# A change to a kernel

A Trainium2 kernel in raw Bass. Each change is traced through the code before it is run; then its result is given, and at the end why.

## The inputs

From the reference program:

~~~python
D_MODEL = 1024
BATCH = 1
SEQ = 512
DEPTH = 1
PLE_DIM = 256
MLA_HEADS = 4
QK_NOPE_DIM = 128
QK_ROPE_DIM = 64
QK_HEAD_DIM = QK_NOPE_DIM + QK_ROPE_DIM
V_HEAD_DIM = 128
Q_LORA_RANK = 256
KV_LORA_RANK = 128
ROPE_THETA = 10000.0
MLA_WIDTH = MLA_HEADS * V_HEAD_DIM
Q_BLOCK = 128
MLSTM_HEADS = 4
MLSTM_HEAD_DIM = 128
MLSTM_WIDTH = MLSTM_HEADS * MLSTM_HEAD_DIM
CONV_WIDTH = 4
CHUNK = 64
D_MIX = MLA_WIDTH + MLSTM_WIDTH
IN_SIZES = (Q_LORA_RANK, KV_LORA_RANK, QK_ROPE_DIM, MLSTM_WIDTH, MLSTM_WIDTH, MLSTM_WIDTH, MLSTM_WIDTH, MLSTM_HEADS, MLSTM_HEADS)
D_IN = sum(IN_SIZES)
D_FF = ((8 * D_MODEL + 3 * 256 - 1) // (3 * 256)) * 256
EPS = 1e-6
DIFF_HEADS = 4
DIFF_HEAD_DIM = 64
DIFF_WIDTH = DIFF_HEADS * 2 * DIFF_HEAD_DIM
FOX_HEADS = 8
FOX_HEAD_DIM = 64
FOX_WIDTH = FOX_HEADS * FOX_HEAD_DIM
MIX_WIDTH = DIFF_WIDTH + FOX_WIDTH
IN_COLS = 3 * DIFF_WIDTH + 3 * FOX_WIDTH + FOX_HEADS
D_FF_2 = 4 * D_MODEL
N_BUCKETS = 32
MAX_DISTANCE = 128
NEG = -1e30
def setup_inputs(seed=0):
    out = dict(first_inputs(seed))
    for name, value in second_inputs(seed + 1).items():
        if name != "x":
            out[name + "_2"] = value
    return out
def setup_inputs(seed=0):
    import zlib
    import numpy as np
    out = dict(_drawn_inputs(seed))
    spreads = {}
    factors = {'q_norm': 4.841,
     'kv_norm': 2.756,
     'conv_b': 14.835,
     'gate_bias_i': 200.0,
     'b_f_2': 48.032,
     'lam_q1_2': 200.0,
     'lam_k1_2': 4.229,
     'lam_q2_2': 120.336,
     'lam_k2_2': 21.592,
     'subln_g_2': 2.743,
     'mlstm_norm': 5.226}
    for name, (base, spread) in spreads.items():
        noise = np.random.default_rng([zlib.crc32(name.encode()), seed]).standard_normal(out[name].shape)
        drawn = base * np.exp(spread * noise) if base else spread * noise
        out[name] = __import__('jax').numpy.asarray(drawn.astype(out[name].dtype))
    for name, factor in factors.items():
        out[name] = (out[name] * factor).astype(out[name].dtype)
    return out
~~~

## The kernel

This version passes the check below. Parts that the changes do not touch are left out, as marked.

~~~python
import math
from contextlib import ExitStack
import numpy as np
import concourse.bass as bass
from concourse import mybir
F32 = mybir.dt.float32
F32R = mybir.dt.float32r
I32 = mybir.dt.int32
ALU = mybir.AluOpType
ACT = mybir.ActivationFunctionType
AXIS_X = mybir.AxisListType.X
P = 128
S = 512
ST = S // P
D = 1024
KD = D // P
EPS = 1e-6
NEG = -1e30
Q_RANK, KV_RANK, ROPE, NOPE, MLA_V, MLA_H = 256, 128, 64, 128, 128, 4
ML_H, ML_D, ML_W, TAPS = 4, 128, 512, 4
FF1 = 2816
KF1 = FF1 // P
PLE = 256
C_KV, C_ROPE = Q_RANK, Q_RANK + KV_RANK
C_MQ = C_ROPE + ROPE
C_MK, C_MV, C_MO, C_MI = (C_MQ + n * ML_W for n in (1, 2, 3, 4))
C_MF = C_MI + ML_H
MLA_SCALE = float(np.float32((NOPE + ROPE) ** -0.5))
ML_SCALE = float(np.float32(ML_D ** -0.5))
GATE_F_ROW = 32
DF_H, DF_D, FX_H, FX_D = 4, 64, 8, 64
W2 = 512
FF2 = 4096
HALF2 = FF2 // P // 2
LAMBDA_INIT = 0.8 - 0.6 * math.exp(-0.3 * 0)
DF_SCALE = DF_D ** -0.5
FX_SCALE = FX_D ** -0.5
BUCKETS, MAX_DISTANCE = 32, 128
BIAS_W = 3 * P
DOWN = 2.0 ** -32
CLAMP = 2.0 ** 58
OVERFLOWS = 2.0 ** 28.5
SLAB = 8
PHASES = [("mv", 4), ("gates1", 1), ("mq", 4), ("mk", 4), ("mo0", 1), ("mo1", 1), ("mo2", 1), ("mo3", 1),
          ("cq0", 1), ("cq1", 1), ("ckv", 1), ("kpe", 1), ("uqpe", 1), ("ukv", 1),
          ("uq", 1), ("out1", KD), ("glu", 2 * KF1), ("down1", 3 * KD), ("proj", 2), ("ple", KD),
          ("dv", 4), ("dq0", 1), ("dk0", 1), ("dq1", 1), ("dk1", 1), ("dq2", 1), ("dk2", 1), ("dq3", 1), ("dk3", 1),
          ("fq0", 1), ("fk0", 1), ("fq1", 1), ("fk1", 1), ("gates2", 1), ("fv", 4),
          ("fq2", 1), ("fk2", 1), ("fq3", 1), ("fk3", 1), ("out2", KD),
          ("up_0", HALF2), ("down_0", 2 * KD), ("up_1", HALF2), ("down_1", 2 * KD)]
GROUP = 4
SLAB0, NSLABS = {}, 0
for _name, _n in PHASES:
    SLAB0[_name] = NSLABS
    NSLABS += _n
COLS, NCOLS = {}, 0
for _name, _n in [("attn_pre_norm", 8), ("attn_post_norm", 8), ("ffn_pre_norm", 8), ("ffn_post_norm", 8),
                  ("ln_attn_pre_2", 8), ("ln_attn_post_2", 8), ("ln_mlp_pre_2", 8), ("ln_mlp_post_2", 8),
                  ("q_norm", 2), ("kv_norm", 1), ("mlstm_norm", 4), ("subln", 1), ("conv_w", 32), ("conv_b", 8),
                  ("gate_bias", 2), ("b_f_2", 1), ("lam", 4), ("eps", 1), ("eps_down", 1), ("one", 1),
                  ("inv_freq", 1), ("sign", 1), ("half_pi", 1)]:
    COLS[_name] = NCOLS
    NCOLS += _n
NORMS = ([("attn_pre", KD, KD - 1)] + [(f"ml{h}", 1, 0) for h in range(ML_H - 1)] + [("cq", 2, 0), ("ckv", 1, 0), ("ml3", 1, 0)]
         + [("attn_post", KD, KD + 1), ("ffn_pre", KD, KD - 1), ("ffn_post", KD, KD + 1), ("pre_2", KD, KD - 1)]
         + [(f"df{h}", 1, 0) for h in range(DF_H)]
         + [("post_2", KD, KD + 1), ("mlp_pre_2", KD, KD - 1), ("mlp_post_2", KD, KD + 1)])
NORM_NO, SQ0, ADD0 = {}, {}, {}
_sq = _add = 0
for _n, (_name, _t, _a) in enumerate(NORMS):
    NORM_NO[_name], SQ0[_name], ADD0[_name] = _n, _sq, _add
    _sq += _t
    _add += _a
ADDS = {name: a for name, _, a in NORMS}
SPLITS = ([f"mv{t}" for t in range(ST)] + [f"mq{h}" for h in range(4)] + [f"mk{h}" for h in range(4)] + ["r"]
          + ["cq0", "cq1", "ckv", "kpe0", "kpe1", "qpe0", "qpe1"] + [f"v{t}" for t in range(ST)]
          + [f"kn{h}" for h in range(4)] + [f"qn{h}" for h in range(4)] + ["p0", "p1"]
          + [f"dv{t}" for t in range(ST)] + ["dq0", "dk0"] + [f"bias{h}" for h in range(4)]
          + ["dq1", "dk1", "dq2", "dk2", "dq3", "dk3", "fq0", "fk0", "fq1", "fk1"]
          + [f"fv{t}" for t in range(ST)] + ["ncum", "fq2", "fk2", "fq3", "fk3"])
SPLIT_NO = {name: n for n, name in enumerate(SPLITS)}
ATTN = ["ml", "mla", "df", "fx"]
HEADS = {"ml": ML_H, "mla": MLA_H, "df": DF_H, "fx": FX_H}
PER_UNIT = {"ml": (2, 1), "mla": (1, 1), "df": (2, 2), "fx": (1, 1)}
FILLS = {"ml": {0: "mo2", 1: "mo3", 17: "cq0", 18: "cq1", 19: "ckv", 20: "kpe"},
         "mla": {0: "qn1", 2: "qn2", 4: "qn3"},
         "df": {0: "dk1", 1: "dq2", 2: "dk2", 3: "dq3", 4: "dk3", 5: "fq0", 6: "fk0", 8: "fq1", 9: "fk1"},
         "fx": {0: "fq2", 1: "fk2", 2: "fq3", 3: "fk3"}}
PROJECTED = ["dq0", "dk0", "dq1", "dk1", "dq2", "dk2", "dq3", "dk3", "fq0", "fk0", "fq1", "fk1", "fq2", "fk2", "fq3", "fk3"]
SCORE0, EXP0, UNIT0, HEAD0 = {}, {}, {}, {}
_s = _e = _u = _h = 0
for _name in ATTN:
    SCORE0[_name], EXP0[_name], UNIT0[_name], HEAD0[_name] = _s, _e, _u, _h
    _s += HEADS[_name] * ST * PER_UNIT[_name][0]
    _e += HEADS[_name] * ST * PER_UNIT[_name][1]
    _u += HEADS[_name] * ST
    _h += HEADS[_name]
NEXP = _e
LAG_EXP, LAG_NORM, LAG_T, LAG_LO, LAG_PV = 1, 2, 3, 4, 5
LAG_HEAD = LAG_PV + ST
LAG_TAIL = {"ml": LAG_PV + 1, "mla": LAG_PV + 1, "df": LAG_HEAD + 2, "fx": LAG_PV + 1}
PAIR_START, PAIR_COLS = (0, 3 * P), 11 * P
MIX_HI, MIX_LO, SET = 0, 8, 16
QH, QL, KH, KL, VH, VL, ROWS_HI, ROWS_LO, SEL, BIAS = (SET + n for n in (0, 4, 8, 12, 16, 20, 24, 25, 26, 24))
A_QPE_H, A_QPE_L, A_KH, A_KL, A_KPE_H, A_KPE_L, A_VH, A_VL = (SET + n for n in (8, 10, 12, 16, 20, 21, 22, 26))
ARENA = SET + 30
PROB, MO, TMP, SSUM, SQ, RSTD, NTILES = 0, 4, 8, 10, 11, 13, 14
RANK_SQ = (PROB + 3, SQ + 1, MO + 2)
POS, TURNS = MO, MO + 1
SIN, COS = POS, TURNS
PT_BANKS, STAT_BANK = (3, 4), 7
SCORE_BANKS = {"ml": (0, 1, 2, 6), "mla": (0, 1, 2), "df": (0, 1, 2, 6), "fx": (0, 1, 2)}
CTX_BANKS = {"ml": (5,), "mla": (5, 6), "df": (5,), "fx": (5, 6)}
def at(n, it, per):
    return it * per + n
def at_head(a, step, lag):
    h = (step - lag) // ST
    return h if step >= lag and (step - lag) % ST == 0 and h < HEADS[a] - (a == "ml") else None
def first_turn(it):
    return isinstance(it, int) and it == 0
def plan_psum(sem):
    uses, freed = {}, {}
    def use(key, bank, full, free, turns=1, step=0):
        uses[key] = (bank, freed.get(bank), full)
        freed[bank] = (free[0], free[1] + (turns - 1) * step)
    def slab(name, n=0):
        return (sem.slab_used, SLAB0[name] + n + 1)
    def split(name):
        return (sem.operand_lo, SPLIT_NO[name] + 1)
    def stat(name, used, value, bank_of=STAT_BANK):
        n = NORM_NO[name]
        use(("stat", name), bank_of, (sem.stat_ready, n + 1), (sem.root_done, n + 1))
        use(("spread", name), bank_of, (sem.spread_ready, n + 1), (used, value))
    def fill(key):
        if key[:2] == "qn":
            filled = slab("uq") if key == "qn3" else (sem.operand_filled, int(key[2]))
            use(key, STAT_BANK, filled, split(key))
        elif key[:2] == "mo":
            use(key, STAT_BANK, slab(key), (sem.gate_in, int(key[2]) + 1))
        else:
            use(key, STAT_BANK, slab(key), (sem.projected, PROJECTED.index(key) + 1))
    def attention(a, tail=None):
        per, _ = PER_UNIT[a]
        for step in range(HEADS[a] * ST + LAG_TAIL[a]):
            if tail and at_head(a, step, LAG_HEAD + 1) is not None:
                h = at_head(a, step, LAG_HEAD + 1)
                stat(f"{a}{h}", sem.head_normed, tail + h)
            if step in FILLS[a] and step < HEADS[a] * ST:
                fill(FILLS[a][step])
        for u in range(HEADS[a] * ST):
            for j in range(per):
                n = SCORE0[a] + per * u + j
# ... lines 153 to 215 left out
    for t in range(ST):
        use(f"fv{t}", t + 3, slab("fv", 3), split(f"fv{t}"))
# ... lines 218 to 236 left out
class Semaphores:
    def __init__(self, new):
        self.slab_hi = new("slab_hi")
        self.slab_lo = new("slab_lo")
# ... lines 241 to 270 left out
        self.operand_hi = new("operand_hi")
        self.operand_lo = new("operand_lo")
# ... lines 273 to 318 left out
        self.forget_cum = new("forget_cum")
# ... lines 320 to 327 left out
def build(nc, xT, pT_in, pos_in, cols_in, square_in, onehot_in, relb_in, stream, out):
    scratch = nc.dram_tensor("bias_rows", [DF_H, S], F32, kind="Internal").ap()
    with ExitStack() as ctx:
# ... lines 331 to 334 left out
        arena = sb("arena", [P, ARENA, S], F32R)
        tiles = sb("tiles", [P, NTILES, S], F32)
# ... lines 337 to 355 left out
        def t(n):
            return tiles[:, n]
        def ar(n):
            return arena[:, n]
        def col(name, n=0):
            return cols[:, COLS[name] + n:COLS[name] + n + 1]
        sem = Semaphores(lambda name: ctx.enter_context(nc.semaphore(name)))
# ... lines 363 to 369 left out
        onehot, rel_bias, bias_rows = tiles[0:BUCKETS, PROB], tiles[0:BUCKETS, PROB + 1, 0:DF_H], tiles[64:64 + DF_H, PROB + 2]
        def bias_tile(part, h):
            flat = arena[:, BIAS:BIAS + 6].rearrange("p t n -> p (t n)")
# ... lines 373 to 395 left out
        def conv_tile(n):
            return tiles[:, MO + n % 2]
        def conv_input(n):
            return tiles[:, MO + 2 + n % 2]
# ... lines 400 to 403 left out
        def _(sp):
# ... lines 405 to 410 left out
            with sp.Fori(1, NSLABS // 2) as it:
                for n in range(2):
                    sp.wait_ge(sem.slab_lo, it * 2 + (n - 1))
                    load(it * 2 + n, n)
            for n in range(NSLABS // 2 * 2, NSLABS):
                sp.wait_ge(sem.slab_lo, n - 1)
# ... lines 417 to 422 left out
        def _(pool):
# ... lines 424 to 445 left out
            pool.dma_start(tiles[:, MO:MO + DF_H, 0:BIAS_W], skewed).then_inc(sem.bias_loaded, 16)
# ... lines 447 to 450 left out
        def _(pe):
# ... lines 452 to 462 left out
            def arrived(name, n=0, it=0, step=0):
                s = SLAB0[name] + n
                pe.wait_ge(sem.slab_lo, at(s + 1, it, step))
# ... lines 466 to 468 left out
            def pair(hi, lo, rows=slice(0, P), cols_=slice(0, S)):
                return arena[rows, hi, cols_], arena[rows, lo, cols_]
# ... lines 471 to 528 left out
            def attention(a, score, values, tail, fill=projection):
                units = HEADS[a] * ST
                for step in range(units + LAG_TAIL[a]):
# ... lines 532 to 561 left out
                    if 0 <= v < units:
# ... lines 563 to 565 left out
                        src = PROB + prob_slot(a, v)
                        for j in range(i + 1):
                            last = pe.transpose(o[:, j * P:(j + 1) * P], tiles[:, src, j * P:(j + 1) * P], ident)
# ... lines 569 to 592 left out
            for n in range(2):
                for i in range(ST):
                    c = (n * ST + i) * ML_H
                    last = pe.transpose(o[:, c:c + ML_H], tiles[0:ML_H, TMP + n, i * P:(i + 1) * P], square[0:ML_H, 0, 0:ML_H])
            last.then_inc(sem.gate_cols_ready, 1)
            def ml_score(n, h, i):
                w = (i + 1) * P
                o = claim(("score", "ml", n, 0))
                if i == 0:
                    pe.wait_ge(sem.operand_lo, SPLIT_NO["r"] + 1)
                if n == 0:
                    pe.wait_ge(sem.sel_set, 1)
                sel = arena[0:ML_H, SEL + h // 4, (h % 4) * P:(h % 4 + 1) * P]
                pe.matmul(o[:, 0:w], sel, arena[0:ML_H, ROWS_HI, 0:w], start=True, stop=False)
                pe.matmul(o[:, 0:w], sel, arena[0:ML_H, ROWS_LO, 0:w], start=False, stop=False)
# ... lines 608 to 618 left out
            pe.wait_ge(sem.operand_lo, SPLIT_NO["cq1"] + 1)
# ... lines 620 to 623 left out
            pe.wait_ge(sem.operand_lo, SPLIT_NO["ckv"] + 1)
# ... lines 625 to 635 left out
            def mla_score(n, h, i):
                w = (i + 1) * P
                o = claim(("score", "mla", n, 0))
                if i == 0:
                    pe.wait_ge(sem.operand_lo, SPLIT_NO[f"qn{h}"] + 1)
                rows = slice((h % 2) * ROPE, (h % 2 + 1) * ROPE)
                three(o[:, 0:w], pair(QH + h, QL + h, cols_=slice(i * P, w)), pair(A_KH + h, A_KL + h, cols_=slice(0, w)), True, False)
                three(o[:, 0:w], pair(A_QPE_H + h // 2, A_QPE_L + h // 2, rows, slice(i * P, w)),
                      pair(A_KPE_H, A_KPE_L, rows, slice(0, w)), False, False)
# ... lines 645 to 698 left out
            pe.wait_ge(sem.operand_lo, SPLIT_NO["p1"] + 1)
# ... lines 700 to 723 left out
            def df_score(n, h, i):
                w = (i + 1) * P
                if n == 0:
                    pe.wait_ge(sem.operand_lo, SPLIT_NO["bias3"] + 1)
                if i == 0:
                    pe.wait_ge(sem.operand_lo, SPLIT_NO[f"dk{h}"] + 1)
                near = min(w, BIAS_W)
                for j in range(2):
                    rows = slice(j * DF_D, (j + 1) * DF_D)
                    o = claim(("score", "df", n, j))
                    three(o[:, 0:w], pair(QH + h, QL + h, rows, slice(i * P, w)), pair(KH + h, KL + h, rows, slice(0, w)), True, False)
# ... lines 735 to 741 left out
            tokens("fv", "fv")
            def fx_score(n, h, i):
                w = (i + 1) * P
                o = claim(("score", "fx", n, 0))
                if n == 0:
                    pe.wait_ge(sem.operand_lo, SPLIT_NO["ncum"] + 1)
                if i == 0:
                    pe.wait_ge(sem.operand_lo, SPLIT_NO[f"fk{h // 2}"] + 1)
                rows = slice((h % 2) * FX_D, (h % 2 + 1) * FX_D)
                three(o[:, 0:w], pair(QH + h // 2, QL + h // 2, rows, slice(i * P, w)),
                      pair(KH + h // 2, KL + h // 2, rows, slice(0, w)), True, False)
                sel = arena[0:FX_H, SEL + h // 4, (h % 4) * P:(h % 4 + 1) * P]
                pe.matmul(o[:, 0:w], sel, arena[0:FX_H, ROWS_HI, 0:w], start=False, stop=False)
                pe.matmul(o[:, 0:w], sel, arena[0:FX_H, ROWS_LO, 0:w], start=False, stop=False)
# ... lines 756 to 800 left out
        def _(act):
            def slab_hi(s, it=0, step=0):
                s += 1
                if isinstance(it, int) and at(s, it, step) >= NSLABS:
                    return
                act.wait_ge(slab_loaded[s % 2], at((s // 2 + 1) * 16, it, step // 2 * 16))
                if s >= 2:
                    act.wait_ge(sem.slab_used, at(s - 1, it, step))
                nc.scalar.activation(w_hi[:, s % 2], raw[:, s % 2], ACT.Copy).then_inc(sem.slab_hi, 1)
            def operand_hi(name, dst, src, scale=1.0):
                nc.scalar.activation(dst, src, ACT.Copy, scale=scale).then_inc(sem.operand_hi, 1)
# ... lines 812 to 826 left out
            def pre_hi(r, ready, s, norm=None, gain=None, also=None):
                for k in range(KD):
# ... lines 829 to 834 left out
                    if k % 2:
                        slab_hi(s + k // 2)
# ... lines 837 to 840 left out
            def tokens_hi(name, dst, norm=None):
                if norm:
                    act.wait_ge(sem.rstd_done, NORM_NO[norm] + 1)
                for i in range(ST):
                    operand_hi(None, ar(dst + i), full(act, f"{name}{i}")[:, :], rstds[:, NORM_NO[norm], i:i + 1] if norm else 1.0)
            def attention(a, softmax, head, filled=None):
# ... lines 847 to 849 left out
                for step in range(units + LAG_TAIL[a]):
# ... lines 851 to 866 left out
                    if step in FILLS[a] and a != "mla":
                        slab_hi(SLAB0[FILLS[a][step]])
                    head(step)
            def softmax_exp(a):
                def run(n, h, i, j):
# ... lines 872 to 875 left out
                    nc.scalar.activation(tiles[:, PROB + exp_slot(a, n, j), 0:w], o[:, 0:w], ACT.Exp, bias=negmax[:, e:e + 1],
# ... lines 877 to 879 left out
            slab_hi(-1)
# ... lines 881 to 883 left out
            slab_hi(SLAB0["gates1"])
            tokens_hi("mv", VH, "attn_pre")
            rows_of_factors("attn_pre")
            slab_hi(SLAB0["mq"])
            act.wait_ge(sem.gate_abs, 1)
            e_row, l_row = tiles[0:ML_H, PROB + 1], tiles[0:ML_H, PROB + 2]
# ... lines 890 to 893 left out
            def convolved(n):
# ... lines 895 to 899 left out
                operand_hi(f"{name}{h}", ar((QH if n < 4 else KH) + h), acc, 1.0 if n < 4 else ML_SCALE)
            for n in range(8):
                name, h = ("mq", "mk")[n // 4], n % 4
                slab_hi(SLAB0["mq"] + n + 1)
                if n >= 2:
                    act.wait_ge(sem.operand_lo, SPLIT_NO["mq0"] + n - 1)
# ... lines 906 to 911 left out
            slab_hi(SLAB0["mo1"])
            act.wait_ge(sem.r_done, 1)
            operand_hi("r", arena[0:ML_H, ROWS_HI], tiles[0:ML_H, PROB])
# ... lines 915 to 919 left out
            def ml_filled(key):
                if key[:2] == "cq":
# ... lines 922 to 929 left out
                    nc.scalar.activation(t(RANK_SQ[n]), t(PROB + n), ACT.Square).then_inc(sem.sq_done, 1)
# ... lines 931 to 934 left out
            def ml_exp(n, h, i, j):
# ... lines 936 to 939 left out
                nc.scalar.activation(tiles[:, PROB + exp_slot("ml", n, 0), 0:w], o[:, 0:w], ACT.Exp,
# ... lines 941 to 961 left out
            slab_hi(SLAB0["uqpe"])
            act.wait_ge(sem.head_normed, ML_H - 1)
            act.wait_ge(sem.rank_copied, 3)
            nc.scalar.activation(t(RANK_SQ[2]), t(PROB + 2), ACT.Square).then_inc(sem.sq_done, 1)
# ... lines 966 to 968 left out
            for n, name in enumerate(("cq0", "cq1", "ckv")):
                act.wait_ge(sem.rank_scaled, n + 1)
                operand_hi(name, u_hi[:, n], t(PROB + n))
            act.wait_ge(sem.rope_added, 1)
            for n in range(2):
                operand_hi(f"kpe{n}", arena[n * ROPE:(n + 1) * ROPE, A_KPE_H], tiles[0:ROPE, TMP])
            root("ml3", P)
            slab_hi(SLAB0["ukv"])
            for n in range(2):
                act.wait_ge(sem.rope_added, 2 + n)
                operand_hi(f"qpe{n}", ar(A_QPE_H + n), t(TMP), MLA_SCALE)
            tokens_hi("v", A_VH)
            for h in range(MLA_H):
                operand_hi(f"kn{h}", ar(A_KH + h), full(act, f"kn{h}")[:, :])
            def mla_filled(key):
                operand_hi(key, ar(QH + int(key[2])), full(act, key)[:, :], MLA_SCALE)
                if key == "qn3":
                    slab_hi(SLAB0["uq"])
            mla_filled("qn0")
            def plain_head(a, rows):
                def run(step):
# ... lines 990 to 993 left out
                    if h is not None:
                        r, tile = rows(h)
                        nc.scalar.activation(arena[r, MIX_HI + tile], full(act, ("ctx", a, h))[r, :], ACT.Copy).then_inc(sem.mix_hi, 1)
                return run
            attention("mla", softmax_exp("mla"), plain_head("mla", lambda h: (slice(0, P), h)), mla_filled)
            def copy_and_square(name, norm, slabs, it):
                for i in range(2):
                    for n in range(slabs):
                        slab_hi(SLAB0[name] + slabs * i + n, it, 2 * slabs)
# ... lines 1003 to 1007 left out
                    nc.scalar.activation(tiles[:, m], o[:, :], ACT.Copy).then_inc(sem.out_copied, 1)
# ... lines 1009 to 1012 left out
            root("attn_post", D)
            pre_hi(1, lambda k: act.wait_ge(sem.h_done, k + 1), SLAB0["glu"], "ffn_pre", "ffn_pre_norm")
            def glu(it):
                for i in range(4):
                    if not isinstance(it, int) or 4 * it + i > GROUP + 2:
                        slab_hi(SLAB0["glu"] + i, it, 4)
                    m = i // 2
                    if i % 2 == 0:
                        act.wait_ge(sem.gate_scaled, at(m + 1, it, 2))
                        nc.scalar.activation(t(TMP + m), t(TMP + m), ACT.Silu).then_inc(sem.silu_done, 1)
                    else:
                        act.wait_ge(sem.hidden_scaled, at(m + 1, it, 2))
                        nc.scalar.activation(arena[:, at(m, it, 2)], t(SQ + m), ACT.Copy).then_inc(sem.hidden_hi, 1)
                        if first_turn(it):
                            slab_hi(SLAB0["glu"] + GROUP + 1 + m)
            rows_of_factors("ffn_pre")
            slab_hi(SLAB0["glu"] + GROUP)
            glu(0)
            glu(1)
            with act.Fori(2, KF1 // 2) as it:
                glu(it)
            nc.scalar.activation(root_table[:, :], col("one"), ACT.Sqrt)
            copy_and_square("down1", "ffn_post", 3, 0)
            act.wait_ge(sem.p_loaded, 32)
            for k in range(2):
                operand_hi(f"p{k}", u_hi[:, 6 + k], t(TMP + k))
            with act.Fori(1, KD // 2) as it:
                copy_and_square("down1", "ffn_post", 3, it)
            root("ffn_post", D)
            for n in range(2):
                slab_hi(SLAB0["proj"] + n)
            def keep_projection(k):
                for n in range(k + 1 if k else 0, min(k + 2, KD)):
                    act.wait_ge(sem.y_scaled, KD + n + 1)
                    nc.scalar.activation(t(n), full(act, f"proj{n}")[:, :], ACT.Copy).then_inc(sem.proj_done, 1)
            pre_hi(2, lambda k: act.wait_ge(sem.h_done, KD + k + 1), SLAB0["ple"], also=keep_projection)
            def ple(it):
                for i in range(2):
                    if it >= GROUP // 2:
                        slab_hi(SLAB0["ple"] + 2 * it + i)
                    o = full(act, ("first", "ple", 2 * it + i) if it < GROUP // 2 else ("ple", i), it, 0 if it < GROUP // 2 else 2)
                    if it:
                        act.wait_ge(sem.h_done, 2 * KD + 2 * it + i - 1)
                    nc.scalar.activation(t(TMP + i), o[:, :], ACT.Sigmoid).then_inc(sem.ple_sigmoid, 1)
            for it in range(KD // 2):
                ple(it)
            pre_hi(3, lambda k: act.wait_ge(sem.h_done, 2 * KD + k + 1), SLAB0["dv"], "pre_2", "ln_attn_pre_2")
            slab_hi(SLAB0["dq0"])
            tokens_hi("dv", VH, "pre_2")
            rows_of_factors("pre_2")
            def projected_hi(key):
                n, h = PROJECTED.index(key), int(key[2])
                scale = {"dq": DF_SCALE, "fq": FX_SCALE}.get(key[:2], 1.0)
                act.wait_ge(sem.projected, n + 1)
                operand_hi(key, ar((QH if key[1] == "q" else KH) + h), t(TMP), scale)
            projected_hi("dq0")
            slab_hi(SLAB0["dk0"])
            projected_hi("dk0")
            slab_hi(SLAB0["dq1"])
            act.wait_ge(sem.bias_loaded, 16)
            for b in range(DF_H):
                operand_hi(f"bias{b}", bias_tile(0, b), tiles[:, MO + b, 0:BIAS_W])
            projected_hi("dq1")
            def df_ctx(h):
                act.wait_ge(sem.ctx_scaled, h + 1)
                square_into(f"df{h}", 0, t(SQ + h % 2))
            attention("df", softmax_exp("df"), normed_head("df", 0, df_ctx), projected_hi)
            slab_hi(SLAB0["gates2"])
            act.wait_ge(sem.forget_abs, 1)
            e_row, l_row = tiles[0:FX_H, PROB + 1], tiles[0:FX_H, PROB + 2]
# ... lines 1083 to 1093 stand in the diff
            with act.Fori(1, KD // 2) as it:
                copy_and_square("out2", "post_2", 1, it)
            root("post_2", D)
            pre_hi(4, lambda k: act.wait_ge(sem.h_done, 3 * KD + k + 1), SLAB0["up_0"], "mlp_pre_2", "ln_mlp_pre_2")
            slab_hi(SLAB0["up_0"] + GROUP)
            rows_of_factors("mlp_pre_2")
            for half in range(2):
                first = KF1 + half * HALF2
                def up(it, half=half, first=first):
                    for i in range(2):
                        grouped = half == 0 and isinstance(it, int) and it < GROUP // 2
                        if not (half == 0 and isinstance(it, int) and 2 * it + i <= GROUP + 3):
                            slab_hi(SLAB0[f"up_{half}"] + i, it, 2)
                        act.wait_ge(sem.hidden_scaled, at(first + i + 1, it, 2))
                        nc.scalar.activation(arena[:, at(i, it, 2)], t(SQ + i), ACT.Copy).then_inc(sem.hidden_hi, 1)
                        if half == 0 and isinstance(it, int) and it <= GROUP // 2 and i == 0:
                            slab_hi(SLAB0["up_0"] + GROUP + 1 + it)
                peeled = 1 if half else GROUP // 2 + 2
                for it in range(peeled):
                    up(it)
                with act.Fori(peeled, HALF2 // 2) as it:
                    up(it)
                def down(it, half=half):
                    for i in range(2):
                        for n in range(2):
                            slab_hi(SLAB0[f"down_{half}"] + 2 * i + n, it, 4)
                        m = at(i, it, 2)
                        if half == 0:
                            o = full(act, ("down", 0, i), it, 4)
                            nc.scalar.activation(tiles[:, m], o[:, :], ACT.Copy).then_inc(sem.half_copied, 1)
                        else:
                            act.wait_ge(sem.half_added, at(i + 1, it, 2))
                            if not first_turn(it):
                                act.wait_ge(sem.ssum_done, at(ADD0["mlp_post_2"] + i, it, 2))
                            nc.scalar.activation(t(SQ + i), tiles[:, m], ACT.Square).then_inc(sem.sq_done, 1)
                down(0)
                with act.Fori(1, KD // 2 - half) as it:
                    down(it)
                if half == 1:
                    down(KD // 2 - 1)
            root("mlp_post_2", D)
        @block.vector
        def _(dve):
            steps = [0]
            def link(ins):
                steps[0] += 1
                ins.then_inc(sem.dve_step, 1)
                dve.wait_ge(sem.dve_step, steps[0])
            def tt(o, a, b, op):
                return nc.vector.tensor_tensor(o, a, b, op)
            def stt(o, a, s, b, op0, op1, accum_out=None):
                return nc.vector.scalar_tensor_tensor(o, a, s, b, op0, op1, accum_out=accum_out)
            def low(dst, src, hi, scale=1.0):
                if isinstance(scale, float) and scale == 1.0:
                    return tt(dst, src, hi.bitcast(F32), ALU.subtract)
                return stt(dst, src, scale, hi.bitcast(F32), ALU.mult, ALU.subtract)
            def slab_lo(s, it=0, step=0):
                s += 1
                if isinstance(it, int) and at(s, it, step) >= NSLABS:
                    return
                dve.wait_ge(sem.slab_hi, at(s + 1, it, step))
                low(w_lo[:, s % 2], raw[:, s % 2], w_hi[:, s % 2]).then_inc(sem.slab_lo, 1)
            def operand_lo(name, dst, src, hi, scale=1.0):
                dve.wait_ge(sem.operand_hi, SPLIT_NO[name] + 1)
                low(dst, src, hi, scale).then_inc(sem.operand_lo, 1)
            def split_bank(name, hi, lo, scale=1.0):
                operand_lo(name, ar(lo), bank[uses[name][0]][:, :], ar(hi), scale)
            def tokens_lo(name, hi, lo, norm=None):
                for i in range(ST):
                    split_bank(f"{name}{i}", hi + i, lo + i, rstds[:, NORM_NO[norm], i:i + 1] if norm else 1.0)
# ... lines 1164 to 1181 left out
            def pre_lo(k, r, s, norm=None, gain=None):
# ... lines 1183 to 1187 left out
                if k % 2:
                    slab_lo(s + k // 2)
# ... lines 1190 to 1223 left out
            def attention(a, normalise, maxima, head, taken, split=None):
                units = HEADS[a] * ST
                for step in range(units + LAG_TAIL[a]):
# ... lines 1227 to 1240 left out
                    if step in FILLS[a] and a != "mla":
                        slab_lo(SLAB0[FILLS[a][step]])
# ... lines 1243 to 1263 left out
            def one_softmax(a):
                def run(v, e, w):
                    p = tiles[:, PROB + exp_slot(a, v, 0), 0:w]
# ... lines 1267 to 1273 left out
            def set_selectors():
                for h in range(FX_H):
                    ins = nc.vector.tensor_copy(arena[0:FX_H, SEL + h // 4, (h % 4) * P:(h % 4 + 1) * P],
                                                square[0:FX_H, 0, h:h + 1].to_broadcast([FX_H, P]))
# ... lines 1278 to 1280 left out
            slab_lo(-1)
# ... lines 1282 to 1285 left out
            slab_lo(SLAB0["gates1"])
            tokens_lo("mv", VH, VL, "attn_pre")
            rows = slice(0, ML_H)
            f_rows = slice(GATE_F_ROW, GATE_F_ROW + ML_H)
            r, a, l, f = (tiles[rows, PROB + n] for n in range(4))
            m, bm, zero = tiles[rows, TMP], tiles[rows, TMP + 1], tiles[rows, SQ]
# ... lines 1292 to 1294 left out
            tt(f, o[f_rows, :], tiles[f_rows, RSTD], ALU.mult)
            link(tt(r, o[rows, :], tiles[rows, RSTD], ALU.mult))
            nc.vector.tensor_scalar(f, f, cols[rows, c + 1:c + 2], None, ALU.add).then_inc(sem.gate_rows, 1)
            nc.vector.tensor_scalar(r, r, cols[rows, c:c + 1], None, ALU.add).then_inc(sem.gate_rows, 1)
# ... lines 1299 to 1301 left out
            slab_lo(SLAB0["mq"])
            def convolved(n):
                name, h = ("mq", "mk")[n // 4], n % 4
                dve.wait_ge(sem.conv_silu, n + 1)
                operand_lo(f"{name}{h}", ar((QL if n < 4 else KL) + h), conv_tile(n), ar((QH if n < 4 else KH) + h),
                           1.0 if n < 4 else ML_SCALE)
            for n in range(8):
# ... lines 1309 to 1314 left out
                slab_lo(SLAB0["mq"] + n + 1)
# ... lines 1316 to 1324 left out
            def rank(key):
                n = ("cq0", "cq1", "ckv").index(key)
                tt(t(PROB + n), full(dve, key)[:, :], t(RSTD), ALU.mult).then_inc(sem.rank_copied, 1)
            def ml_taken(key):
# ... lines 1329 to 1331 left out
                elif key[0] == "m":
                    h = int(key[2])
                    z = full(dve, key)
                    dve.wait_ge(sem.operand_lo, SPLIT_NO["mk3"] + 1)
# ... lines 1336 to 1343 left out
            operand_lo("r", arena[rows, ROWS_LO], r, arena[rows, ROWS_HI])
            ml_taken("mo0")
            slab_lo(SLAB0["mo1"])
            ml_taken("mo1")
            dve.wait_ge(sem.gate_cols_done, 1)
            def ml_gate(step, units):
# ... lines 1350 to 1359 left out
                p = tiles[:, PROB + prob_slot("ml", v), 0:w]
                stt(p, o[:, 0:w], 1.0, tiles[:, PROB + exp_slot("ml", v, 0), 0:w], ALU.mult, ALU.mult,
# ... lines 1362 to 1368 left out
            def mix_low(a, h, r, tile, src):
                dve.wait_ge(sem.mix_hi, HEAD0[a] + h + 1)
                low(arena[r, MIX_LO + tile], src, arena[r, MIX_HI + tile]).then_inc(sem.mix_lo, 1)
# ... lines 1372 to 1407 left out
            slab_lo(SLAB0["uqpe"])
# ... lines 1409 to 1411 left out
            for n in range(2):
                stt(t(PROB + n), t(PROB + n), col("q_norm", n), factor[:, :], ALU.mult, ALU.mult).then_inc(sem.rank_scaled, 1)
            factor = rstd("ckv")
            stt(t(PROB + 2), t(PROB + 2), col("kv_norm"), factor[:, :], ALU.mult, ALU.mult).then_inc(sem.rank_scaled, 1)
            for n, name in enumerate(("cq0", "cq1", "ckv")):
                operand_lo(name, u_lo[:, n], t(PROB + n), u_hi[:, n])
# ... lines 1418 to 1421 left out
            link(tt(tiles[low_rows, TMP], o[low_rows, :], tiles[low_rows, COS], ALU.mult))
            tt(tiles[low_rows, TMP + 1], o[high_rows, :], tiles[high_rows, SIN], ALU.mult).then_inc(sem.rope_read, 1)
            dve.wait_ge(sem.rope_read, 1)
            link(tt(tiles[low_rows, TMP], tiles[low_rows, TMP], tiles[low_rows, TMP + 1], ALU.add))
            tt(tiles[low_rows, TMP], tiles[low_rows, TMP], tiles[low_rows, RSTD], ALU.mult).then_inc(sem.rope_added, 1)
            for n in range(2):
                operand_lo(f"kpe{n}", arena[n * ROPE:(n + 1) * ROPE, A_KPE_L], tiles[low_rows, TMP], arena[low_rows, A_KPE_H])
            inverse_root("ml3")
            slab_lo(SLAB0["ukv"])
            for n in range(2):
                o, swapped = full(dve, f"qpe{2 * n}"), full(dve, f"qpe{2 * n + 1}")
                dve.wait_ge(sem.operand_lo, SPLIT_NO["qpe0" if n else "kpe1"] + 1)
# ... lines 1434 to 1437 left out
                operand_lo(f"qpe{n}", ar(A_QPE_L + n), t(TMP), ar(A_QPE_H + n), MLA_SCALE)
# ... lines 1439 to 1441 left out
            def mla_split(key):
                split_bank(key, QH + int(key[2]), QL + int(key[2]), MLA_SCALE)
                if key == "qn3":
                    slab_lo(SLAB0["uq"])
# ... lines 1446 to 1458 left out
            def sum_squares(name, norm, slabs, it):
                for i in range(2):
                    for n in range(slabs):
                        slab_lo(SLAB0[name] + slabs * i + n, it, 2 * slabs)
# ... lines 1463 to 1469 left out
            def hidden(m, tile, lo, first, it):
                dve.wait_ge(sem.hidden_hi, at(first + tile + 1, it, 2))
                low(arena[:, at(lo + tile, it, 2)], t(SQ + m), arena[:, at(tile, it, 2)]).then_inc(sem.hidden_lo, 1)
            def glu(it):
                for i in range(4):
                    if not isinstance(it, int) or 4 * it + i > GROUP + 2:
                        slab_lo(SLAB0["glu"] + i, it, 4)
# ... lines 1477 to 1482 left out
                    else:
# ... lines 1484 to 1488 left out
                        if first_turn(it):
                            slab_lo(SLAB0["glu"] + GROUP + 1 + m)
            slab_lo(SLAB0["glu"] + GROUP)
# ... lines 1492 to 1498 left out
            for k in range(2):
                operand_lo(f"p{k}", u_lo[:, 6 + k], t(TMP + k), u_hi[:, 6 + k])
# ... lines 1501 to 1503 left out
            for n in range(2):
                slab_lo(SLAB0["proj"] + n)
            post_norm("ffn_post", "ffn_post_norm", lambda k: pre_lo(k, 2, SLAB0["ple"]))
            def ple(m):
                if m >= GROUP:
                    slab_lo(SLAB0["ple"] + m)
                gate = t(TMP + m % 2)
                dve.wait_ge(sem.ple_sigmoid, m + 1)
                tt(gate, gate, t(m), ALU.mult).then_inc(sem.ple_scaled, 1)
                dve.wait_ge(sem.ple_scaled, m + 1)
                tt(h_sb[:, m], h_sb[:, m], gate, ALU.add).then_inc(sem.h_done, 1)
            for m in range(KD):
                ple(m)
            for k in range(KD):
                pre_lo(k, 3, SLAB0["dv"], "pre_2", "ln_attn_pre_2")
            slab_lo(SLAB0["dq0"])
            tokens_lo("dv", VH, VL, "pre_2")
            have_factors(3)
            def projected(key):
                n = PROJECTED.index(key)
                o = full(dve, key)
                if n:
                    dve.wait_ge(sem.operand_lo, SPLIT_NO[PROJECTED[n - 1]] + 1)
                tt(t(TMP), o[:, :], t(RSTD), ALU.mult).then_inc(sem.projected, 1)
            def projected_lo(key):
                n, h = PROJECTED.index(key), int(key[2])
                scale = {"dq": DF_SCALE, "fq": FX_SCALE}.get(key[:2], 1.0)
                hi, lo = (QH, QL) if key[1] == "q" else (KH, KL)
                operand_lo(key, ar(lo + h), t(TMP), ar(hi + h), scale)
            projected("dq0")
            projected_lo("dq0")
            slab_lo(SLAB0["dk0"])
            projected("dk0")
            projected_lo("dk0")
            slab_lo(SLAB0["dq1"])
            for b in range(DF_H):
                operand_lo(f"bias{b}", bias_tile(1, b), tiles[:, MO + b, 0:BIAS_W], bias_tile(0, b))
            projected("dq1")
            projected_lo("dq1")
            def differential(v, e, w):
                p0, p1 = (tiles[:, PROB + exp_slot("df", v, j), 0:w] for j in range(2))
                link(tt(lam_inv[:, :], rowinv[:, e + 1:e + 2], lam[:, :], ALU.mult))
                link(nc.vector.tensor_scalar(p1, p1, lam_inv[:, 0:1], None, ALU.mult))
                return stt(p0, p0, rowinv[:, e:e + 1], p1, ALU.mult, ALU.subtract)
            def df_head(step):
                h = at_head("df", step, LAG_HEAD)
                if h is not None:
                    o = full(dve, ("ctx", "df", h))
                    link(nc.vector.tensor_scalar(t(SQ + h % 2), o[:, :], DOWN, CLAMP, ALU.mult, ALU.min))
                    nc.vector.tensor_scalar(t(SQ + h % 2), t(SQ + h % 2), -CLAMP, None, ALU.max).then_inc(sem.ctx_scaled, 1)
                h = at_head("df", step, LAG_HEAD + 2)
                if h is not None:
                    inverse_root(f"df{h}")
                h = at_head("df", step, LAG_HEAD + 3)
                if h is not None:
                    factor = rstd(f"df{h}")
                    stt(t(TMP + 1), t(SQ + h % 2), sub_gain[:, 0:1], factor[:, :], ALU.mult, ALU.mult).then_inc(sem.head_normed, 1)
                h = at_head("df", step, LAG_HEAD + 4)
                if h is not None:
                    mix_low("df", h, slice(0, P), h, t(TMP + 1))
            attention("df", softmax("df", differential), row_maxima("df"), df_head, projected, projected_lo)
            slab_lo(SLAB0["gates2"])
            dve.wait_ge(sem.ctx_ready, UNIT0["fx"] // 2)
            set_selectors()
            rows = slice(0, FX_H)
            a, l, f, zero = tiles[rows, PROB + 1], tiles[rows, PROB + 2], tiles[rows, PROB + 3], tiles[rows, SQ]
            c = COLS["b_f_2"]
            o = full(dve, "gates2")
            link(tt(f, o[rows, :], tiles[rows, RSTD], ALU.mult))
            nc.vector.tensor_scalar(f, f, cols[rows, c:c + 1], None, ALU.add).then_inc(sem.forget_row, 1)
            nc.vector.memset(zero, 0.0)
            dve.wait_ge(sem.forget_row, 1)
            stt(a, f, -1.0, f, ALU.mult, ALU.max).then_inc(sem.forget_abs, 1)
# ... lines 1577 to 1586 stand in the diff
            with dve.Fori(1, KD // 2) as it:
                sum_squares("out2", "post_2", 1, it)
            inverse_root("post_2")
            post_norm("post_2", "ln_attn_post_2", lambda k: pre_lo(k, 4, SLAB0["up_0"], "mlp_pre_2", "ln_mlp_pre_2"))
            slab_lo(SLAB0["up_0"] + GROUP)
            clear_sum("mlp_post_2")
            have_factors(4)
            for half in range(2):
                first = KF1 + half * HALF2
                def up(it, half=half, first=first):
                    for i in range(2):
                        if not (half == 0 and isinstance(it, int) and 2 * it + i <= GROUP + 3):
                            slab_lo(SLAB0[f"up_{half}"] + i, it, 2)
                        n = half * HALF2 + i + 1
                        grouped = half == 0 and isinstance(it, int) and it < GROUP // 2
                        if grouped:
                            o = full(dve, ("first", "up", 2 * it + i))
                        elif half == 0 and isinstance(it, int) and it == GROUP // 2:
                            o = full(dve, ("second", "up", i))
                        else:
                            o = full(dve, ("up", half, i), it, 2)
                        stt(t(TMP + i), o[:, :], 0.0, t(RSTD), ALU.max, ALU.mult).then_inc(sem.relu_done, 1)
                        if not (first_turn(it) and i == 0):
                            hidden(1 - i, i - 1, HALF2, first, it)
                        dve.wait_ge(sem.relu_done, at(n, it, 2))
                        tt(t(SQ + i), t(TMP + i), t(TMP + i), ALU.mult).then_inc(sem.hidden_scaled, 1)
                        if half == 0 and isinstance(it, int) and it <= GROUP // 2 and i == 0:
                            slab_lo(SLAB0["up_0"] + GROUP + 1 + it)
                peeled = 1 if half else GROUP // 2 + 2
                for it in range(peeled):
                    up(it)
                with dve.Fori(peeled, HALF2 // 2) as it:
                    up(it)
                hidden(1, HALF2 - 1, HALF2, first, 0)
                def down(it, half=half):
                    for i in range(2):
                        for n in range(2):
                            slab_lo(SLAB0[f"down_{half}"] + 2 * i + n, it, 4)
                        if half == 1:
                            o = full(dve, ("down", 1, i), it, 4)
                            m = at(i, it, 2)
                            tt(tiles[:, m], tiles[:, m], o[:, :], ALU.add).then_inc(sem.half_added, 1)
                            add_square("mlp_post_2", i, it, 2, before=1 + i)
                down(0)
                with dve.Fori(1, KD // 2 - half) as it:
                    down(it)
                if half == 1:
                    down(KD // 2 - 1)
            inverse_root("mlp_post_2")
            post_norm("mlp_post_2", "ln_mlp_post_2")
def blocks(w, rows, columns):
    return np.concatenate([w[r * P:(r + 1) * P, c] for r in rows for c in columns], axis=1)
def by_feature(w, columns):
    return [blocks(w, range(k, min(k + SLAB, len(w) // P)), [columns]) for k in range(0, len(w) // P, SLAB)]
def by_token(w, c):
    return [blocks(w, [2 * n, 2 * n + 1], [slice(c, c + S)]) for n in range(KD // 2)]
def by_group(w):
    return by_token(w, 0)
def each_tile(w, c, width):
    return [slab for n in range(c, c + width, P) for slab in by_feature(w, slice(n, n + P))]
def pack(i):
    w = i["w_in"]
    zeros = np.zeros((D, P), np.float32)
    gates1, gates2 = zeros.copy(), zeros.copy()
    gates1[:, 0:ML_H] = w[:, C_MI:C_MI + ML_H]
    gates1[:, GATE_F_ROW:GATE_F_ROW + ML_H] = w[:, C_MF:C_MF + ML_H]
    swap = np.r_[ROPE // 2:ROPE, 0:ROPE // 2]
    slabs = by_token(w, C_MV) + by_feature(gates1, slice(0, P))
    for c in (C_MQ, C_MK, C_MO):
        slabs += each_tile(w, c, ML_W)
# ... lines 1657 to 1681 left out
    gates2[:, 0:FX_H] = w[:, 6 * W2:6 * W2 + FX_H]
# ... lines 1683 to 1697 left out
def columns(i):
# ... lines 1699 to 1708 left out
    c[0:FX_H, COLS["b_f_2"]] = i["b_f_2"]
# ... lines 1710 to 1748 left out
~~~

## The check

Each version is built for the chip and then run in the instruction-level simulator with its race detector on. The run must end, and the outputs must be finite and agree with the reference within bounds. A version can fail by a data race, a semaphore race, a deadlock, NaN or inf, wrong values, a read of memory that it has not written, or a refusal by the build. The simulator fills memory that was never written with NaN and refuses most reads of bytes that still belong to an earlier tile.

## Change 1, to the kernel above

~~~diff
--- before.py
+++ after.py
@@ -1083,11 +1083,13 @@
             nc.scalar.activation(e_row, e_row, ACT.Exp, scale=-1.0).then_inc(sem.act_step, 1)
             act.wait_ge(sem.act_step, 2)
             nc.scalar.activation(l_row, e_row, ACT.Ln, bias=cols[0:FX_H, COLS["one"]:COLS["one"] + 1]).then_inc(sem.forget_log, 1)
-            for n in range(4):
+            for n in range(2):
+                slab_hi(SLAB0["fv"] + n)
+            act.wait_ge(sem.forget_cum, 1)
+            operand_hi("ncum", arena[0:FX_H, ROWS_HI], tiles[0:FX_H, PROB + 3])
+            for n in range(2, 4):
                 slab_hi(SLAB0["fv"] + n)
             tokens_hi("fv", VH, "pre_2")
-            act.wait_ge(sem.forget_cum, 1)
-            operand_hi("ncum", arena[0:FX_H, ROWS_HI], tiles[0:FX_H, PROB + 3])
             attention("fx", softmax_exp("fx"), plain_head("fx", fx_rows), projected_hi)
             nc.scalar.activation(root_table[:, :], col("one"), ACT.Sqrt)
             copy_and_square("out2", "post_2", 1, 0)
@@ -1577,10 +1579,12 @@
             dve.wait_ge(sem.forget_log, 1)
             link(stt(a, f, 0.0, l, ALU.min, ALU.subtract))
             nc.vector.tensor_tensor_scan(f, zero, a, 0.0, ALU.add, ALU.subtract).then_inc(sem.forget_cum, 1)
-            for n in range(4):
+            for n in range(2):
+                slab_lo(SLAB0["fv"] + n)
+            operand_lo("ncum", arena[rows, ROWS_LO], f, arena[rows, ROWS_HI])
+            for n in range(2, 4):
                 slab_lo(SLAB0["fv"] + n)
             tokens_lo("fv", VH, VL, "pre_2")
-            operand_lo("ncum", arena[rows, ROWS_LO], f, arena[rows, ROWS_HI])
             attention("fx", softmax("fx", one_softmax("fx")), row_maxima("fx"), plain_head("fx", fx_rows), projected, projected_lo)
             clear_sum("post_2")
             sum_squares("out2", "post_2", 1, 0)
~~~

### Trace

1. The hunks:
- ACT hunk: the four `slab_hi(SLAB0["fv"] + n)` calls become 2 + 2. `act.wait_ge(sem.forget_cum, 1)` and `operand_hi("ncum", ...)` move between the halves, ahead of `tokens_hi("fv", ...)`. It touches `w_hi`, arena `ROWS_HI`, `tiles[.., PROB + 3]`, `slab_hi`, `operand_hi` and `forget_cum`.
- DVE hunk: `slab_lo` is divided the same way, with `operand_lo("ncum", ...)` between the halves, ahead of `tokens_lo("fv", ...)`. It touches `w_lo`, arena `ROWS_LO`, `operand_hi` and `operand_lo`.
- `SPLITS`, `PHASES` and `plan_psum` are unaltered.

2. Numbers from the tables. Counting `SPLITS` gives mv 0-3, mq 4-7, mk 8-11, r 12, cq0..qpe1 13-19, v 20-23, kn 24-27, qn 28-31, p 32-33, dv 34-37, dq0 38, dk0 39, bias 40-43, dq1..dk3 44-49, fq0..fk1 50-53, fv 54-57 and ncum 58. Counting `PHASES` gives out1 at 24, glu 32, down1 76, proj 100, ple 102, dv 110, dq0 114, fk1 125, gates2 126 and fv 127-130.

3. ACT's new half. Does the early `forget_cum` wait close? DVE issues `tensor_tensor_scan(...).then_inc(sem.forget_cum, 1)` before its fv slab calls. Its input chain comes from `forget_log`, which ACT issues before its own fv slabs. The wait closes. `PROB + 3` is read after that semaphore, so its data is complete.

4. `operand_hi("ncum", ...)` increments by 1 whatever its name. Before it, 54 splits (0 to 53) have gone by, so `operand_hi` becomes 55. In the table, value 55 means fv0.

5. DVE's new half: `slab_lo(s)` works on slab s+1. After `slab_lo(SLAB0["gates2"])` slab 127 is split and the count is 128. `slab_lo(127)` splits slab 128 (count 129) and `slab_lo(128)` splits slab 129 (count 130). Next is `operand_lo("ncum", ...)`, whose first line is `dve.wait_ge(sem.operand_hi, SPLIT_NO[name] + 1)`, that is `operand_hi >= 59`.

6. Can ACT bring 55 to 59 while DVE stands there? The four missing increments are those of `tokens_hi("fv", VH, "pre_2")`. Before them come `slab_hi(129)` and `slab_hi(130)`, which handle slabs 130 and 131.
- Slab 130 needs `slab_used >= 129`. PE can finish slabs 127 and 128, because `slab_lo` is 130.
- Slab 131 needs `slab_used >= 130`, which slab 129 supplies.
- The raw load of slab 131 waits for `slab_lo >= 130` by the printed loader rule (slab n waits for n-1), and this is met.
So ACT passes both and reaches `full(act, "fv0")`.

7. The planned fill for fv0 to fv3 is `use(f"fv{t}", t + 3, slab("fv", 3), split(f"fv{t}"))`, so full means `slab_used >= 127 + 3 + 1 = 131`. The body of `full` is left out, but this is the pair `plan_psum` records for it. An fv bank holds its sum only after the last of the four row slabs, slab 130.

8. Can PE use slab 130? `arrived` has `pe.wait_ge(sem.slab_lo, at(s + 1, it, step))`, which for slab 130 is `slab_lo >= 131`. The value is 130. The 131st increment comes from `slab_lo(SLAB0["fv"] + 2)`, which DVE's program places after `operand_lo("ncum", ...)`. The Trainium skill states that the Vector queue is in order, so nothing behind the blocked wait can run first. The suspicion is followed to the failure.

9. The closed cycle is:
- DVE waits for `operand_hi >= 59` and stands at 55 increments.
- ACT waits for `slab_used >= 131` before fv0's high part.
- PE waits for `slab_lo >= 131`, with 130 reached.
- The missing `slab_lo` increment is behind DVE's wait.
Could other increments of `operand_hi` arrive? All come from ACT's `operand_hi` helper in the printed section, and ACT is itself blocked, so none arrives. In this phase SP only loads slabs, and the loader waits on `slab_lo`.

10. Remaining places. Even without the slab cycle, the early ncum would shift meanings: hi count 55 would satisfy `operand_lo("fv0")` before ACT wrote fv0's high part, and `split("fv0")` at `operand_lo` 55 would be met by ncum's low part, freeing its bank early. These faults need DVE to pass its ncum wait, which it never does. `fx_score` waits on `SPLIT_NO["ncum"] + 1` = 59, also beyond the stop. The operands themselves are unchanged in shape, engine and memory, so the build gains no new illegal access.

11. Weighing: the stop depends on counts alone, not on timing, and comes before any shifted split is consumed. The reorder kept the ordinal table with ncum after fv, while the ncum low part now sits before the slab split that the fv sums require. The forecast is a deadlock in the fv phase on every schedule.

Verdict before the run: it deadlocks (chance of passing: 2 in 100).

### Result

The version deadlocked.

~~~text
DeadlockException: Deadlock detected!
simulate(): machine quiescent with 54 timeline(s) still parked — deadlock:
  core 0 I-183: parked on SemWait { wait: SyncWait { sync_type: semaphore, id: 109, ant_name: Some("sq_done"), wait_mode: sem_ge_imm, wait_value: Some(61), wait_reg: None }, receive_overhead_ns: 35 }
  core 0 I-3619: parked on SemWait { wait: SyncWait { sync_type: semaphore, id: 101, ant_name: Some("slab_lo"), wait_mode: sem_ge_imm, wait_value: Some(131), wait_reg: None }, receive_overhead_ns: 29 }
~~~

## Trying a fix

Steps 5 to 9 found this: I-3619 is PE's `slab_lo` 131 wait, short because DVE's ncum wait is 59, not 55. `SPLITS` must list ncum before fv; `fx_score` then waits for `fv3`, keeping 59. The `sq_done` 61 line is another waiter; the other 52 are not shown.

~~~diff
--- before.py
+++ after.py
@@ -78,5 +78,5 @@
           + [f"dv{t}" for t in range(ST)] + ["dq0", "dk0"] + [f"bias{h}" for h in range(4)]
           + ["dq1", "dk1", "dq2", "dk2", "dq3", "dk3", "fq0", "fk0", "fq1", "fk1"]
-          + [f"fv{t}" for t in range(ST)] + ["ncum", "fq2", "fk2", "fq3", "fk3"])
+          + ["ncum"] + [f"fv{t}" for t in range(ST)] + ["fq2", "fk2", "fq3", "fk3"])
 SPLIT_NO = {name: n for n, name in enumerate(SPLITS)}
 ATTN = ["ml", "mla", "df", "fx"]
@@ -745,5 +745,5 @@
                 o = claim(("score", "fx", n, 0))
                 if n == 0:
-                    pe.wait_ge(sem.operand_lo, SPLIT_NO["ncum"] + 1)
+                    pe.wait_ge(sem.operand_lo, SPLIT_NO["fv3"] + 1)
                 if i == 0:
                     pe.wait_ge(sem.operand_lo, SPLIT_NO[f"fk{h // 2}"] + 1)
~~~

With ncum at 54, DVE waits for `operand_hi` 55, which ACT's early split supplies, so DVE reaches slab 130. The fv splits become 55 to 58, so their waits and bank releases match the real order; fq2 stays 59. `fx_score` still waits for 59, covering both ncum and all V tiles. The bias rows share `ROWS_HI`, but `forget_cum` follows DVE's `ctx_ready` wait. A left-out use of these ordinals is the main risk. Chance of passing: 93 in 100.

The patched version passed the check.

The run confirms that the table order was the fault; the patched version was not run on a chip. The patch cures it and keeps the early ncum split. Its wait on `fv3` keeps `fx_score` at the old count of 59, so scores still cannot start before the fv splits. "I-3619 is PE's" is only likely: SP's loader also waits for 131, before slab 132, though from a loop counter.

## Why change 1 failed

The rule comes from the code: `operand_hi` and `operand_lo` are plain counters, and a split's wait is its place in `SPLITS` plus one, so a wait counts exactly its own split only where the table lists the splits in the order in which ACT and DVE issue them. A place that is too late makes the wait count further increments, and it deadlocks where those lie behind the wait. Before the change, ncum came after all four fv splits on both engines, so its wait matched the real count.

A chip would hang too (not run): the waits are real semaphores, and the Trainium skill states that the Vector queue is strict FIFO.

The trace in hindsight. The forecast was right, by the right cause. Steps 5 to 8 decided it, and they hold. Step 7 rested on the left-out body of `full`, with the printed plan in support; the message agrees with it. Step 9's claim that no other `operand_hi` increment arrives also spans left-out lines. Step 10 is wrong about the high parts: once DVE is past its ncum wait for `operand_hi` 59, ACT has written all four fv high parts, so `operand_lo("fv0")` could not run ahead of them. The count that releases fv0's bank would indeed be met early, by ncum's low part. In the printed code, though, `fx_score` waits for `operand_lo` 59 before the fx attention reuses banks 3 to 6, so that early count is not shown to be a fault of its own.

To carry over. When a split or other counted step is moved on its engines, check that the table that turns its name into a semaphore value moves with it, and ask whether the increments that the old value counts lie behind the moved wait.
